# Schedule of the attention phase: the projection and decode work placed beside each attention unit, and the timing of the attention head-norm steps

A Trainium2 kernel in raw Bass, reviewed for correctness before it was run.

## The reference

~~~python
import math
import jax, jax.numpy as jnp
from jax import lax
import numpy as np
D_MODEL = 1024
BATCH = 1
SEQ = 512
DEPTH = 1
DEC_BATCH = 8
DEC_SEQ = 1
PAST_LEN = 256
PAGE_SIZE = 128
N_META = 16
MIX_WIDTH = D_MODEL
H_M = 4
D_V_M = MIX_WIDTH // 2 // H_M
D_QK_M = D_V_M // 2
H_DA = 4
D_V_DA = MIX_WIDTH // 2 // H_DA
D_QK_DA = D_V_DA // 2
CHUNK = 128
Q_BLOCK = 128
N_GROUPS = 4
EXPERTS_PER_GROUP = 8
N_EXPERTS = N_GROUPS * EXPERTS_PER_GROUP
TOP_K_IN_GROUP = 2
D_EXPERT = D_MODEL // 4
EPS = 1e-6
FORGET_BIAS = 3.0
PROJ_SIZES = (H_M * D_QK_M, H_M * D_QK_M, H_M * D_V_M, H_M * D_V_M, H_M, H_M,
              H_DA * 2 * D_QK_DA, H_DA * 2 * D_QK_DA, H_DA * D_V_DA)
PROJ_WIDTH = sum(PROJ_SIZES)
kernel_name = 'hymba_mlstm_diffattn_hmoe_step'
def split_points():
    return tuple(int(o) for o in np.cumsum(PROJ_SIZES)[:-1])
def rms_norm(x, g):
    x32 = x.astype(jnp.float32)
    return x32 * lax.rsqrt(jnp.mean(x32 * x32, axis=-1, keepdims=True) + EPS) * g.astype(jnp.float32)
def split_maps(rows):
    r = rows.reshape(rows.shape[0], rows.shape[1], H_DA, 2, D_QK_DA)
    return r[:, :, :, 0].transpose(0, 2, 1, 3), r[:, :, :, 1].transpose(0, 2, 1, 3)
def mixer_inputs(x, g, w_in, b_gates):
    B, T = x.shape[0], x.shape[1]
    h = rms_norm(x, g).astype(x.dtype)
    p = h @ w_in
    mq, mk, mv, mo, mi, mf, dq, dk, dv = jnp.split(p, split_points(), axis=-1)
    def heads(a, hd):
        return a.reshape(B, T, -1, hd).transpose(0, 2, 1, 3).astype(jnp.float32)
    q = heads(mq, D_QK_M)
    k = heads(mk, D_QK_M) * (D_QK_M ** -0.5)
    v = heads(mv, D_V_M)
    gates = jnp.concatenate([mi, mf], axis=-1).astype(jnp.float32) + b_gates.astype(jnp.float32)
    ig = gates[..., :H_M].transpose(0, 2, 1)
    lf = jax.nn.log_sigmoid(gates[..., H_M:]).transpose(0, 2, 1)
    k_rows = dk.reshape(B, T, H_DA, 2 * D_QK_DA)
    v_rows = dv.reshape(B, T, H_DA, D_V_DA)
    q1, q2 = split_maps(dq.reshape(B, T, H_DA, 2 * D_QK_DA))
    return (q, k, v, ig, lf), mo, q1, q2, k_rows, v_rows
def mlstm_chunk(state, xs):
    C, n, m = state
    q, k, v, ig, lf = xs
    L = q.shape[2]
    b = jnp.cumsum(lf, axis=-1)
    causal = jnp.arange(L)[:, None] >= jnp.arange(L)[None, :]
    log_w = jnp.where(causal, b[..., :, None] - b[..., None, :] + ig[..., None, :], -jnp.inf)
    log_inter = b + m[..., None]
    m_row = jnp.maximum(log_inter, jnp.max(log_w, axis=-1))
    w_intra = jnp.exp(log_w - m_row[..., None])
    w_inter = jnp.exp(log_inter - m_row)
    s = jnp.einsum('bhtd,bhsd->bhts', q, k) * w_intra
    num = jnp.einsum('bhts,bhsv->bhtv', s, v) + w_inter[..., None] * jnp.einsum('bhvd,bhtd->bhtv', C, q)
    den = jnp.sum(s, axis=-1) + w_inter * jnp.einsum('bhd,bhtd->bht', n, q)
    h = num / jnp.maximum(jnp.abs(den), jnp.exp(-m_row))[..., None]
    b_last = b[..., -1]
    log_ws = b_last[..., None] - b + ig
    m_new = jnp.maximum(m + b_last, jnp.max(log_ws, axis=-1))
    ws = jnp.exp(log_ws - m_new[..., None])
    wc = jnp.exp(m + b_last - m_new)
    C_new = wc[..., None, None] * C + jnp.einsum('bhs,bhsv,bhsd->bhvd', ws, v, k)
    n_new = wc[..., None] * n + jnp.einsum('bhs,bhsd->bhd', ws, k)
    return (C_new, n_new, m_new), h
def mlstm_prompt(q, k, v, ig, lf):
    B, H = q.shape[0], q.shape[1]
    init = (jnp.zeros((B, H, D_V_M, D_QK_M), jnp.float32),
            jnp.zeros((B, H, D_QK_M), jnp.float32),
            jnp.zeros((B, H), jnp.float32))
    st, h_meta = mlstm_chunk(init, tuple(a[:, :, :N_META] for a in (q, k, v, ig, lf)))
    n_chunks = SEQ // CHUNK
    def to_chunks(a):
        r = a[:, :, N_META:]
        return jnp.moveaxis(r.reshape(B, H, n_chunks, CHUNK, *r.shape[3:]), 2, 0)
    st, h_real = lax.scan(mlstm_chunk, st, tuple(to_chunks(a) for a in (q, k, v, ig, lf)))
    h_real = jnp.moveaxis(h_real, 0, 2).reshape(B, H, SEQ, D_V_M)
    return jnp.concatenate([h_meta, h_real], axis=2), st
def diff_attn(q1, q2, k1, k2, v, q_pos, k_pos, lam):
    scale = D_QK_DA ** -0.5
    mask = k_pos[None, :] <= q_pos[:, None]
    s1 = jnp.einsum('bhqd,bhkd->bhqk', q1, k1).astype(jnp.float32) * scale
    s2 = jnp.einsum('bhqd,bhkd->bhqk', q2, k2).astype(jnp.float32) * scale
    a1 = jax.nn.softmax(jnp.where(mask, s1, -jnp.inf), axis=-1)
    a2 = jax.nn.softmax(jnp.where(mask, s2, -jnp.inf), axis=-1)
    return jnp.einsum('bhqk,bhkv->bhqv', a1 - lam * a2, v)
def diff_attn_prompt(q1, q2, k1, k2, v, lam):
    B, H = q1.shape[0], q1.shape[1]
    T = N_META + SEQ
    k_pos = jnp.arange(T)
    out_meta = diff_attn(q1[:, :, :N_META], q2[:, :, :N_META], k1[:, :, :N_META], k2[:, :, :N_META],
                         v[:, :, :N_META], jnp.arange(N_META), jnp.arange(N_META), lam)
    n_blocks = SEQ // Q_BLOCK
    def to_blocks(a):
        return jnp.moveaxis(a[:, :, N_META:].reshape(B, H, n_blocks, Q_BLOCK, D_QK_DA), 2, 0)
    starts = N_META + jnp.arange(n_blocks) * Q_BLOCK
    def one_block(args):
        q1b, q2b, start = args
        return diff_attn(q1b, q2b, k1, k2, v, start + jnp.arange(Q_BLOCK), k_pos, lam)
    out_real = lax.map(one_block, (to_blocks(q1), to_blocks(q2), starts))
    out_real = jnp.moveaxis(out_real, 0, 2).reshape(B, H, SEQ, D_V_DA)
    return jnp.concatenate([out_meta, out_real], axis=2)
def mixer_output(h_m, mo, a, g_m, g_da, lam_init, w_out, dtype):
    B, T = mo.shape[0], mo.shape[1]
    hm = rms_norm(h_m, g_m).transpose(0, 2, 1, 3).reshape(B, T, H_M * D_V_M) * jax.nn.sigmoid(mo.astype(jnp.float32))
    ha = (rms_norm(a, g_da) * (1.0 - lam_init)).transpose(0, 2, 1, 3).reshape(B, T, H_DA * D_V_DA)
    return jnp.concatenate([hm, ha], axis=-1).astype(dtype) @ w_out
def moe_ffn(h, w_group, b_group, w_router, b_router, w_gate, w_up, w_down):
    N = h.shape[0]
    g_probs = jax.nn.softmax((h @ w_group).astype(jnp.float32) + b_group.astype(jnp.float32), axis=-1)
    g_idx = jnp.argmax(g_probs, axis=-1)
    g_p = jnp.max(g_probs, axis=-1, keepdims=True)
    e_logits = ((h @ w_router).astype(jnp.float32) + b_router.astype(jnp.float32)).reshape(N, N_GROUPS, EXPERTS_PER_GROUP)
    e_in = jnp.einsum('ng,nge->ne', jax.nn.one_hot(g_idx, N_GROUPS, dtype=jnp.float32), e_logits)
    top_v, top_i = lax.top_k(e_in, TOP_K_IN_GROUP)
    top_p = jax.nn.softmax(top_v, axis=-1) * g_p
    expert_id = g_idx[:, None] * EXPERTS_PER_GROUP + top_i
    gates = jnp.sum(jax.nn.one_hot(expert_id, N_EXPERTS, dtype=jnp.float32) * top_p[..., None], axis=1)
    y = jnp.zeros((N, h.shape[1]), jnp.float32)
    for e in range(N_EXPERTS):
        act = jax.nn.silu(h @ w_gate[e]) * (h @ w_up[e])
        y = y + gates[:, e:e + 1] * (act @ w_down[e]).astype(jnp.float32)
    return y.astype(h.dtype)
def setup_inputs(seed: int = 0) -> dict:
    key = jax.random.key(seed)
    ks = jax.random.split(key, 32)
    n_pages = PAST_LEN // PAGE_SIZE
    n_pool = (DEC_BATCH * n_pages * 5) // 4
    nrm = jax.random.normal
    f32 = jnp.float32
    page_table = jax.random.permutation(ks[7], n_pool)[:DEC_BATCH * n_pages].reshape(DEC_BATCH, n_pages).astype(jnp.int32)
    b_gates = jnp.concatenate([0.1 * nrm(ks[11], (DEPTH, H_M), f32),
                               FORGET_BIAS + 0.5 * nrm(ks[12], (DEPTH, H_M), f32)], axis=-1)
    return {
        'x_prompt': nrm(ks[0], (BATCH, SEQ, D_MODEL), f32),
        'x_sample': nrm(ks[1], (DEC_BATCH, DEC_SEQ, D_MODEL), f32),
        'cache_k': nrm(ks[2], (DEPTH, n_pool, PAGE_SIZE, H_DA, 2 * D_QK_DA), f32),
        'cache_v': nrm(ks[3], (DEPTH, n_pool, PAGE_SIZE, H_DA, D_V_DA), f32),
        'state_C': nrm(ks[4], (DEPTH, DEC_BATCH, H_M, D_V_M, D_QK_M), f32),
        'state_n': nrm(ks[5], (DEPTH, DEC_BATCH, H_M, D_QK_M), f32),
        'state_m': nrm(ks[6], (DEPTH, DEC_BATCH, H_M), f32),
        'page_table': page_table,
        'meta_tokens': nrm(ks[8], (N_META, D_MODEL), f32),
        'norm_mix': 1.0 + 0.02 * nrm(ks[9], (DEPTH, D_MODEL), f32),
        'w_in': nrm(ks[10], (DEPTH, D_MODEL, PROJ_WIDTH), f32) * D_MODEL ** -0.5,
        'b_gates': b_gates,
        'head_norm_m': 1.0 + 0.02 * nrm(ks[13], (DEPTH, D_V_M), f32),
        'lambda_q1': 0.1 * nrm(ks[14], (DEPTH, D_QK_DA), f32),
        'lambda_k1': 0.1 * nrm(ks[15], (DEPTH, D_QK_DA), f32),
        'lambda_q2': 0.1 * nrm(ks[16], (DEPTH, D_QK_DA), f32),
        'lambda_k2': 0.1 * nrm(ks[17], (DEPTH, D_QK_DA), f32),
        'head_norm_da': 1.0 + 0.02 * nrm(ks[18], (DEPTH, D_V_DA), f32),
        'w_out': nrm(ks[19], (DEPTH, MIX_WIDTH, D_MODEL), f32) * MIX_WIDTH ** -0.5,
        'norm_ffn': 1.0 + 0.02 * nrm(ks[20], (DEPTH, D_MODEL), f32),
        'w_group': nrm(ks[21], (DEPTH, D_MODEL, N_GROUPS), f32) * D_MODEL ** -0.5,
        'b_group': 0.01 * nrm(ks[22], (DEPTH, N_GROUPS), f32),
        'w_router': nrm(ks[23], (DEPTH, D_MODEL, N_EXPERTS), f32) * D_MODEL ** -0.5,
        'b_router': 0.01 * nrm(ks[24], (DEPTH, N_EXPERTS), f32),
        'w_gate_e': nrm(ks[25], (DEPTH, N_EXPERTS, D_MODEL, D_EXPERT), f32) * D_MODEL ** -0.5,
        'w_up_e': nrm(ks[26], (DEPTH, N_EXPERTS, D_MODEL, D_EXPERT), f32) * D_MODEL ** -0.5,
        'w_down_e': nrm(ks[27], (DEPTH, N_EXPERTS, D_EXPERT, D_MODEL), f32) * D_EXPERT ** -0.5,
        'norm_final': 1.0 + 0.02 * nrm(ks[28], (D_MODEL,), f32),
    }
def reference(x_prompt, x_sample, cache_k, cache_v, state_C, state_n, state_m, page_table,
              meta_tokens, norm_mix, w_in, b_gates, head_norm_m, lambda_q1, lambda_k1, lambda_q2,
              lambda_k2, head_norm_da, w_out, norm_ffn, w_group, b_group, w_router, b_router,
              w_gate_e, w_up_e, w_down_e, norm_final):
    T = N_META + SEQ
    xp = jnp.concatenate([jnp.broadcast_to(meta_tokens.astype(x_prompt.dtype)[None], (BATCH, N_META, D_MODEL)), x_prompt], axis=1)
    xs = x_sample
    kp_l, vp_l, Cp_l, np_l, mp_l = [], [], [], [], []
    ks_l, vs_l, Cs_l, ns_l, ms_l = [], [], [], [], []
    for l in range(DEPTH):
        lam_init = 0.8 - 0.6 * math.exp(-0.3 * l)
        lam = (jnp.exp(jnp.sum(lambda_q1[l].astype(jnp.float32) * lambda_k1[l].astype(jnp.float32)))
               - jnp.exp(jnp.sum(lambda_q2[l].astype(jnp.float32) * lambda_k2[l].astype(jnp.float32))) + lam_init)
        m_in, mo_p, q1p, q2p, kr_p, vr_p = mixer_inputs(xp, norm_mix[l], w_in[l], b_gates[l])
        hm_p, (C_p, n_p, m_p) = mlstm_prompt(*m_in)
        k1p, k2p = split_maps(kr_p)
        a_p = diff_attn_prompt(q1p, q2p, k1p, k2p, vr_p.transpose(0, 2, 1, 3).astype(jnp.float32), lam)
        xp = xp + mixer_output(hm_p, mo_p, a_p, head_norm_m[l], head_norm_da[l], lam_init, w_out[l], xp.dtype)
        m_in_s, mo_s, q1s, q2s, kr_s, vr_s = mixer_inputs(xs, norm_mix[l], w_in[l], b_gates[l])
        st0 = (state_C[l].astype(jnp.float32), state_n[l].astype(jnp.float32), state_m[l].astype(jnp.float32))
        (C_s, n_s, m_s), hm_s = mlstm_chunk(st0, m_in_s)
        k_past = cache_k[l][page_table].reshape(DEC_BATCH, PAST_LEN, H_DA, 2 * D_QK_DA)
        v_past = cache_v[l][page_table].reshape(DEC_BATCH, PAST_LEN, H_DA, D_V_DA)
        k_all = jnp.concatenate([k_past, kr_s.astype(k_past.dtype)], axis=1)
        v_all = jnp.concatenate([v_past, vr_s.astype(v_past.dtype)], axis=1)
        k1s, k2s = split_maps(k_all)
        a_s = diff_attn(q1s, q2s, k1s, k2s, v_all.transpose(0, 2, 1, 3).astype(jnp.float32),
                        PAST_LEN + jnp.arange(DEC_SEQ), jnp.arange(PAST_LEN + DEC_SEQ), lam)
        xs = xs + mixer_output(hm_s, mo_s, a_s, head_norm_m[l], head_norm_da[l], lam_init, w_out[l], xs.dtype)
        hp = rms_norm(xp, norm_ffn[l]).astype(xp.dtype).reshape(BATCH * T, D_MODEL)
        hs = rms_norm(xs, norm_ffn[l]).astype(xs.dtype).reshape(DEC_BATCH * DEC_SEQ, D_MODEL)
        y = moe_ffn(jnp.concatenate([hp, hs], axis=0), w_group[l], b_group[l], w_router[l], b_router[l],
                    w_gate_e[l], w_up_e[l], w_down_e[l])
        xp = xp + y[:BATCH * T].reshape(BATCH, T, D_MODEL)
        xs = xs + y[BATCH * T:].reshape(DEC_BATCH, DEC_SEQ, D_MODEL)
        kp_l.append(kr_p.astype(cache_k.dtype)); vp_l.append(vr_p.astype(cache_v.dtype))
        Cp_l.append(C_p.astype(state_C.dtype)); np_l.append(n_p.astype(state_n.dtype)); mp_l.append(m_p.astype(state_m.dtype))
        ks_l.append(kr_s.astype(cache_k.dtype)); vs_l.append(vr_s.astype(cache_v.dtype))
        Cs_l.append(C_s.astype(state_C.dtype)); ns_l.append(n_s.astype(state_n.dtype)); ms_l.append(m_s.astype(state_m.dtype))
    y_prompt = rms_norm(xp, norm_final)[:, N_META:].astype(x_prompt.dtype)
    y_sample = rms_norm(xs, norm_final).astype(x_sample.dtype)
    return (y_prompt, y_sample,
            jnp.stack(kp_l), jnp.stack(vp_l), jnp.stack(Cp_l), jnp.stack(np_l), jnp.stack(mp_l),
            jnp.stack(ks_l), jnp.stack(vs_l), jnp.stack(Cs_l), jnp.stack(ns_l), jnp.stack(ms_l))
_drawn_inputs = setup_inputs
def setup_inputs(seed=0):
    import zlib
    import numpy as np
    out = dict(_drawn_inputs(seed))
    spreads = {}
    factors = {'head_norm_m': 12.229,
     'head_norm_da': 8.634,
     'b_group': 3.101,
     'norm_final': 7.442,
     'lambda_q1': 5.78,
     'norm_ffn': 4.344,
     'b_router': 7.302}
    for name, (base, spread) in spreads.items():
        noise = np.random.default_rng([zlib.crc32(name.encode()), seed]).standard_normal(out[name].shape)
        drawn = base * np.exp(spread * noise) if base else spread * noise
        out[name] = __import__('jax').numpy.asarray(drawn.astype(out[name].dtype))
    for name, factor in factors.items():
        out[name] = (out[name] * factor).astype(out[name].dtype)
    return out
~~~

## The kernel before

This version passed the check below.

Parts that the change does not touch are left out, as marked.

~~~python
import math
from contextlib import ExitStack
import concourse.bass as bass
from concourse import mybir
D = 1024
SEQ = 512
NMETA = 16
NDEC = 8
PAST = 256
PAGE = 128
NPAGES = PAST // PAGE
NPOOL = 20
H = 4
DQ = 64
DV = 128
NEXP = 32
NGRP = 4
EPG = NEXP // NGRP
DE = 256
KC = D // 128
FC = DE // 128
EPS = 1e-6
LAM_INIT = 0.8 - 0.6 * math.exp(-0.3 * 0)
NT = SEQ // 128
# ... lines 25 to 27 left out
TOK = SEQ + N4
NTILES = NT + 1
SLOTS = 64
PAIRS = NEXP // 2
ASSIGN = 2 * (SEQ + NMETA + NDEC)
XBLOCKS = (ASSIGN - 1) // SLOTS
XPAIRS = (XBLOCKS + 1) // 2 + 1
XBLOCKS = 2 * XPAIRS
XROW = NEXP * SLOTS
DUMP = XROW + XBLOCKS * SLOTS
GROWS = DUMP + 256
SECOND = 1024
assert TOK <= SECOND
NPAIRS = GROWS // 128
NOROW = 1 << 20
NOROOM = 4096
MAXQ = (SEQ + NMETA + NDEC) // SLOTS
STATIC = PAIRS + 1
LASTLY = (T4, 0, 1, 2, 3)
NSETS = 3
EARLY = NSETS
FULL = 10
TURNS = [(n, n) for n in range(FULL + 1)] + [(FULL, PAIRS)] + [(n, n) for n in range(FULL + 1, PAIRS)]
STATIC = len(TURNS)
LAST = {n: i for i, (n, c) in enumerate(TURNS)}
W_COLS = dict(mqk=0, mv=512, mo=1024, gates=1536, dq=1544, dk=2056, dv=2568)
BLOCKS = ["dv", "dq", "dk", "mqk", "mv", "mo", "wo0", "wo1"]
PROJ = BLOCKS[:6]
FEATURE = ("dq", "dk", "mqk")
UNITS = [(j, h) for j in (4, 0, 1, 2, 3) for h in range(H)]
def nrows(j):
    return 128 if j < NT else N4
def col(j):
    return 128 * j
def schedule():
    order = [("xt", 0), ("xt", 1)]
    for m in range(NT):
        order += [("acc", "dv", m)] + ([("xt", m + 2)] if m + 2 < NTILES else [])
    order += [("small", "dv")]
    def block(b):
        items = [("acc", b, m) for m in range(4)] + [("small", b)]
        if b != "dv" and b != "mo":
            items += [("ft", b)]
        if b == "dk":
            items += [("tok", "dk", j) for j in range(NT)]
        if b == "mqk":
            items += [("tok", "mk", j) for j in range(NT)]
        return items
    dk = block("dk")
    order += block("dq") + [("gates",)]
    for m in range(4):
        order += [dk[m], ("decscore", 2 * m), ("decscore", 2 * m + 1)] + ([("rowexp",)] if m == 1 else [])
    order += dk[4:] + [("rows",)]
    mqk, mv, mo = block("mqk"), block("mv"), block("mo")
    back = [("rct",)] + mqk[:1] + [("decsm",)] + mqk[1:] + [("dect",)] + mv[:1] + [("decmix",)] + mv[1:3] + [("decmix2",)]
    back += mv[3:4] + [("decsel",)] + mv[4:] + mo[:2]
    halves = lambda items: [part for i in items for part in ([("pre",) + i[1:], i] if i[0] == "acc" else [i])]
    back = halves(back)
    work = {"pre": 4, "acc": 4, "small": 4, "decmix": 3, "decmix2": 3}
    done, selected = 0, False
    total = sum(work.get(i[0], 1) for i in back)
    whole, normed, prev = [], None, None
    for n, u in enumerate(UNITS):
        if prev:
            order.append(("tp",) + prev)
        order.append(("qk",) + u)
        if normed is not None:
            order.append(("ona", normed))
        while back and (n == len(UNITS) - 1 or done + work.get(back[0][0], 1) / 2 < total * (n + 1) / len(UNITS)):
            done += work.get(back[0][0], 1)
            selected |= back[0][0] == "decsel"
            order.append(back.pop(0))
        if normed is not None:
            order.append(("oa", normed))
            normed = None
        if prev:
            order.append(("pv",) + prev)
            whole += [prev[0]] if prev[1] == H - 1 else []
        if selected and whole and n < len(UNITS) - 1:
            normed = whole.pop(0)
            order.append(("hsa", normed))
        prev = u
    inner = tuple(i[1] for i in order if i[0] == "hsa")
    outer = [j for j in range(NTILES) if j not in inner]
    fill = iter(halves(mo[2:4]) + mo[4:] + [("wa", j, half) for j in range(NT) for half in range(2)] + [("wa", T4, 0)])
    more = lambda: [next(fill)]
    sig = iter([("sig", j, half) for j in range(NTILES) for half in range(2)])
    gate = lambda: [next(sig)]
    norm = lambda kind: [(kind, j) for j in outer]
    order += [("decay", 0)] + more() + [("tp",) + prev, ("mqk_s", 0)] + more() + [("pv",) + prev] + norm("hsa")
    order += [("decay", 1), ("mpa", 0)] + gate() + more() + [("mqk_s", 1)] + norm("ona") + more() + [("mpb", 0), ("decay", 2)]
    order += norm("oa") + gate() + more() + [("mpa", 1)] + gate() + more() + [("mqk_s", 2)] + gate() + more()
    order += [("mpb", 1), ("decay", 3), ("mdec1",)] + more() + [("mpa", 2)] + gate() + more() + [("mqk_s", 3), ("wsk",)] + more()
    order += [("mpb", 2)] + gate() + more() + [("mpa", 3)] + gate() + more() + [("mdec2",), ("mpb", 3)] + more()
    order += [("hs", 0), ("hs", 1)] + gate() + [("on", 0)] + gate() + [("hs", 2), ("on", 1), ("cfin",)] + more()
    order += gate() + [("ot", 0)]
    assert not list(fill) and not list(sig)
    for j in range(NTILES):
        order += [(k, j + d) for k, d in (("hs", 3), ("on", 2), ("ot", 1)) if j + d < NTILES]
        norm = [("rt", j - 1), ("xn", j - 1)] if j else []
        order += norm + [("wo", j, 0)] if j == T4 else [("wo", j, 0)] + norm
        order += [("wo", j, 1)] if j < T4 else []
        order += [("logit", j - 1)] if j else []
        order += [("mdec3",)] if j == 2 else []
    order += [("rt", T4), ("xn", T4), ("logit", T4), ("rank",), ("invert",), ("order",), ("weights",)]
    return order
ORDER = schedule()
def small_bank(b):
    return "a0" if b == "mo" else "t"
def last_half(item):
    return item[0] == "wo" and (item[2] == 1 or item[1] == T4)
def banks_of(item):
    kind = item[0]
    if kind == "xt":
        return ("Sa",) if item[1] % 2 == 0 else ("Sb",)
    if kind == "acc":
        return ("a%d" % (item[2] % 2),)
    if kind in ("wo", "wa"):
        return ("a%d" % item[2],)
    if kind == "small":
        return (small_bank(item[1]),)
    if kind == "tp":
        return ("t", "m") if item[1] < NT else ("m",)
    if kind == "tok":
        return ("pt"[item[2] % 2],)
    if kind == "rt":
        return ("Sb" if item[1] < T4 else "Sa",)
    return {"ot": ("Sa",), "gates": ("t", "p"), "ft": ("p",),
            "rct": ("t",), "decsm": ("t",), "dect": ("p",), "decmix": ("t",), "decmix2": ("p",), "decsel": ("t",), "qk": ("Sa", "Sb"), "pv": ("p",),
            "mqk_s": ("Sa", "Sb"), "mpa": ("t",), "mpb": ("p",), "oa": ("t",), "mdec2": ("t",), "cfin": ("t",),
            "logit": ("t",), "rank": ("p",), "invert": ("t",)}.get(kind, ())
def fillings():
    count, nth = {}, {}
    for item in ORDER:
        for b in banks_of(item):
            region = b.rstrip("2")
            nth[item, b] = count.get(region, 0)
            count[region] = count.get(region, 0) + 1
    return nth, count
NTH, TOTAL = fillings()
NCONST = 15
NFIN = 5
def counted(match, base=0):
    return {item: base + n + 1 for n, item in enumerate(i for i in ORDER if match(i))}
RSQ = counted(lambda i: i[0] in ("hsa", "hs") or last_half(i), NTILES)
SUMS = counted(lambda i: i[0] in ("hsa", "hs"))
NORMED = counted(lambda i: i[0] in ("ona", "on"))
INNER = [i for i in ORDER[:ORDER.index(("decay", 0))] if i[0] == "hsa"]
OFF = [0, 512, 896, 1152]
def build(nc, x_prompt, x_sample, cache_k, cache_v, state_C, state_n, state_m, page_table, meta_tokens,
# ... lines 178 to 182 left out
    ALU, ACT, AX = mybir.AluOpType, mybir.ActivationFunctionType, mybir.AxisListType
    ctx = ExitStack()
    with ctx:
        def sb(name, shape, dt=f32):
            return ctx.enter_context(nc.sbuf_tensor(name, shape, dt))
        def sem(name):
            return ctx.enter_context(nc.semaphore(name))
        def dram(name, shape):
            return nc.dram_tensor(name, shape, f32, kind="Internal").ap()
# ... lines 192 to 199 left out
        XHT = sb("XHT", [128, 2 * NTILES * D + KC * TOK])
        X = XHT[:, 0:NTILES * D].rearrange("p (j d) -> p j d", d=D)
        HO = XHT[:, NTILES * D:2 * NTILES * D].rearrange("p (j d) -> p j d", d=D)
        hT = XHT[:, 2 * NTILES * D:].rearrange("p (k t) -> p k t", t=TOK)
        WS = sb("WS", [128, 18432])
        FT = sb("FT", [128, 12 * TOK])
        DVt = sb("DVt", [128, NTILES, H * DV])
        MVA = sb("MVA", [128, NTILES, H, DV + 1])
        MO = sb("MO", [128, NTILES, H * DV])
        MK = sb("MK", [128, NTILES, H * DQ])
# ... lines 210 to 222 left out
        RC = sb("RC", [128, NTILES, 68])
# ... lines 224 to 252 left out
        mqkT = FT[:, 8 * TOK:12 * TOK].rearrange("p (m t) -> p m t", t=TOK)
        feat = {"dq": dqT, "dk": dkT, "mqk": mqkT}
        hn = [HO[:, 0, :], HO[:, 1, :]]
        tokst = [HO[:, n // 2, 512 * (n % 2):512 * (n % 2) + 512] for n in range(6)]
        blkslot = [WS[:, 4096 * s:4096 * (s + 1)].rearrange("p (k n) -> p k n", n=512) for s in range(3)]
        SC = WS[:, 12288:18432]
        GB = SC[:, 0:H * TOK].rearrange("p (h t) -> p h t", t=TOK)
        WTs = [(SC[:, o:o + 1280], SC[0:NMETA, o + 1280:o + 1280 + TOK]) for o in (2208, 4040)]
        P2 = [SC[:, o:o + 2 * 528].rearrange("p (m s) -> p m s", m=2) for o in (2208, 4040)]
        AT = SC[:, 5096:5096 + 640].rearrange("p (b t) -> p b t", t=128)
        R = SC[:, 4040:4040 + TOK]
# ... lines 264 to 276 left out
        QB = WS[:, 10240:10240 + 2048].rearrange("p (b d) -> p b d", d=DQ)
        dvflat = DVt[:, :, :].rearrange("p a b -> p (a b)")
        sqd, junk2 = dvflat[:, 0:D], dvflat[:, D:2 * D]
        bank = [ctx.enter_context(nc.psum_tensor("bank%d" % n, [128, 512], f32)) for n in (0, 1)]
        Sps = ctx.enter_context(nc.psum_tensor("scores", [128, 2, 1024], f32))
        pt_, pp_ = (ctx.enter_context(nc.psum_tensor(n, [128, 512], f32)) for n in ("bank_t", "bank_p"))
        PS = {"a0": bank[0], "a1": bank[1], "t": pt_, "p": pp_, "m": Sps[:, 1, 896:1024]}
# ... lines 284 to 347 left out
        XG = [DVt[:, 0:2, :].rearrange("p a b -> p (a b)"), DVt[:, 2:4, :].rearrange("p a b -> p (a b)")]
        mvflat = MVA[:, :, :, :].rearrange("p a b c -> p (a b c)")
        YO = [mvflat[:, 0:D], mvflat[:, D:2 * D]]
        hflat = XHT[:, 2 * NTILES * D:]
        xT = [hflat[:, 2048 + 1024 * s:3072 + 1024 * s].rearrange("p (k t) -> p k t", t=128) for s in range(2)]
        SG = [dvflat[:, 2048 + 256 * s:2304 + 256 * s] for s in range(2)]
        AB = [mvflat[:, 2048 + 256 * s:2304 + 256 * s] for s in range(2)]
# ... lines 355 to 361 left out
        L = Lt[:, :, :]
# ... lines 363 to 369 left out
        MM = piece(96).bitcast(bf16)
# ... lines 371 to 374 left out
        GONE = piece(NPAIRS)
        CX = piece(32 * MAXQ)
# ... lines 377 to 399 left out
        TE = sb("TE", [1, XBLOCKS + 1], i32)
        TP = nold[0:1, 0, 0:NEXP].bitcast(i32)
        pw = sb("pw", [128, 2, NTILES])
        YG = [WS[:, 2 * D * j:2 * D * (j + 1)].rearrange("p (c d) -> p c d", c=2) for j in range(NTILES)]
# ... lines 404 to 408 left out
        def drained(eng, item, b):
            eng.wait_ge(freed[b.rstrip("2")], NTH[item, b] + 1)
        def reuse(eng, done, turns):
            if not (isinstance(turns, int) and turns == 0):
                eng.wait_ge(done, turns)
        def count(kind, *rest):
            n = 0
# ... lines 416 to 427 left out
        DEC = [(b, p) for b in range(NDEC) for p in range(NPAGES)]
        UIDX = {u: n for n, u in enumerate(UNITS)}
        block = ctx.enter_context(nc.Block())
        @block.sync
        def _(sp):
            small = [(gffn[:, :], norm_ffn[0].rearrange("(p k) -> p k", k=KC)),
                     (bgi[:, :], b_gates[0, 0:H].rearrange("(h a) -> h a", a=1)),
                     (bgf[:, :], b_gates[0, H:2 * H].rearrange("(h a) -> h a", a=1)),
# ... lines 436 to 442 left out
                     (dr[S0:N4, 0:4], state_m[0])]
            small += [(lamv[:, n, :], v[0].partition_broadcast(128))
                      for n, v in enumerate((lambda_q1, lambda_k1, lambda_q2, lambda_k2))]
            def load_x(j):
                sp.dma_start(X[:, j, :], x_prompt[0, 128 * j:128 * (j + 1), :]).then_inc(x_in[j], 16)
# ... lines 448 to 470 left out
            sp.wait_ge(dr_zeroed, 1)
            assert len(small) == NCONST
            for dst, src in small:
                sp.dma_start(dst, src, allow_slow_non_contiguous=True).then_inc(const_in, 16)
            load_block(2)
            for item in ORDER:
                kind = item[0]
                if kind == "small" and PROJ.index(item[1]) + 3 < len(BLOCKS):
                    load_block(PROJ.index(item[1]) + 3)
                if kind == "small":
                    drained(sp, item, small_bank(item[1]))
                    if item[1] == "dq":
                        sp.dma_start(dec_q, tokst[0][S0:N4]).then_inc(dq_out, 16)
                        sp.wait_ge(dq_out, 16)
                        for b in range(len(qring)):
                            sp.dma_start(qring[b], dec_q[b].partition_broadcast(128)).then_inc(q_in[b], 16)
                    elif item[1] == "dk":
# ... lines 488 to 496 left out
                    elif item[1] == "dv":
# ... lines 498 to 502 left out
                        sp.dma_start(v_sample[0, :, 0].rearrange("t h d -> t (h d)"),
                                     DVt[S0:N4, T4, :]).then_inc(v_out, 16)
                    elif item[1] == "mqk":
                        sp.dma_start(dec_mq, MQ4[S0:N4]).then_inc(dm_out, 16)
                        sp.dma_start(dec_mk, MK[S0:N4, T4, :]).then_inc(dm_out, 16)
                elif kind == "decscore" and item[1] + len(qring) < NDEC:
                    b = item[1]
                    sp.wait_ge(page_used, NPAGES * (b + 1))
                    sp.dma_start(qring[b], dec_q[b + len(qring)].partition_broadcast(128)).then_inc(q_in[b], 16)
                elif kind == "tok":
                    name, j = item[1:]
                    if name == "dk":
# ... lines 515 to 522 left out
                elif kind == "rows":
                    sp.wait_ge(g_out, 16)
                    sp.wait_ge(squares, NTILES)
                    sp.dma_start(GB, g_rows.rearrange("h t -> (h t)").partition_broadcast(128)
                                 .rearrange("p (h t) -> p h t", t=TOK)).then_inc(g_in, 16)
                elif kind == "dect":
                    sp.wait_ge(dec_coef, 1)
                    sp.dma_start(dec_ps.rearrange("(r a) -> r a", a=1), Sq[:, PAST:PAST + 1],
# ... lines 531 to 565 left out
                elif kind == "xn":
# ... lines 567 to 571 left out
                    if j == 3:
# ... lines 573 to 575 left out
                        down(3, 3)
                elif kind == "ot" and item[1] == 0:
                    after(sp, ("mpb", H - 1), "p")
                    after(sp, ("wa", T4, 0), "a0")
# ... lines 580 to 582 left out
                elif kind == "cfin":
# ... lines 584 to 587 left out
                    sp.dma_start(gfin, norm_final.partition_broadcast(128)).then_inc(gfin_in, 16)
            sp.wait_ge(block_used, len(BLOCKS))
            gate(2, 2)
            gate(3, 3)
# ... lines 592 to 642 left out
            for j in range(NT):
                for c in range(2):
                    sp.dma_start(YG[j][:, c], src[128 * j:128 * (j + 1), c]).then_inc((x_back, y_in)[c][j], 16)
            for n, j in enumerate(LASTLY):
                if j < NT:
                    for half in range(2):
# ... lines 649 to 658 left out
        def _(pool):
# ... lines 660 to 726 left out
            pool.wait_ge(pages_ready, 1)
            for n, (b, p) in enumerate(DEC):
                if n >= 4:
                    pool.wait_ge(page_used, n - 3)
                gather(kring[n % 4], cache_k, b, p, page_in[n % 4])
                if n == 3:
                    decode_masks()
            for n, (b, p) in enumerate(DEC):
                if n < 4:
                    pool.wait_ge(page_used, n + 13)
# ... lines 737 to 742 left out
            for item in ORDER:
                kind = item[0]
                if kind == "decay":
# ... lines 746 to 754 left out
                    pool.wait_ge(decay_masked, h + 1)
                elif kind in ("hsa", "hs"):
                    j = item[1]
                    n = nrows(j)
                    heads = slice(4, 8) if kind == "hsa" else slice(0, 4)
                    rsqrt(rr8[0:n, j, heads], ss8[0:n, j, heads], DV, sums_ready, SUMS[item])
                elif last_half(item):
# ... lines 762 to 766 left out
            def fetch(i):
# ... lines 768 to 773 left out
                pool.indirect_dma_start(XG[s], None, tok_rows,
                                        bass.IndirectOffsetOnAxis(ap=slot_ids[:, c, 0:1].bitcast(u32), axis=0),
                                        bounds_check=TOK - 1, oob_is_err=False).then_inc(xg_in[s], 16)
            def store(i):
                s = i % 2
# ... lines 779 to 781 left out
                pool.indirect_dma_start(out_rows, bass.IndirectOffsetOnAxis(ap=slot_ids[:, c, 1:2].bitcast(u32), axis=0),
                                        YO[s], None, bounds_check=2 * SECOND - 1, oob_is_err=False).then_inc(y_out[s], 16)
            for i in range(3):
                fetch(i)
# ... lines 786 to 798 left out
            def further_pair(i):
# ... lines 800 to 802 left out
                pool.indirect_dma_start(XG[0], None, tok_rows,
                                        bass.IndirectOffsetOnAxis(ap=row_ids[:, :].bitcast(u32), axis=0),
                                        bounds_check=TOK - 1, oob_is_err=False).then_inc(xg_in[0], 16)
                pool.wait_ge(y0, y_due)
                pool.wait_ge(y1, y_due)
# ... lines 808 to 811 left out
                pool.indirect_dma_start(out_rows, bass.IndirectOffsetOnAxis(ap=out_ids[:, :].bitcast(u32), axis=0),
                                        YO[0], None, bounds_check=2 * SECOND - 1, oob_is_err=False).then_inc(y_out[0], 16)
                pool.wait_ge(y_out[0], out_due)
                pool.reg_add(out_due, out_due, 16)
            more = further_blocks(pool)
            further(pool, more, further_pair)
            pool.nop().then_inc(all_out, 1)
            for k, j in enumerate(LASTLY):
                n = nrows(j)
                rsqrt(rr[0:n, 10 + j:11 + j], ss[0:n, 10 + j:11 + j], D, fsq, k + 1)
        @block.scalar
        def _(act):
# ... lines 824 to 843 left out
            for item in ORDER:
                kind = item[0]
                if kind == "gates":
# ... lines 847 to 856 left out
                    act.activation(rE[:, :], rE[:, :], ACT.Ln, bias=1.0).then_inc(rows_ln, 1)
                elif kind == "acc":
                    b, m = item[1:]
                    after(act, item, "a%d" % (m % 2))
                    src = PS["a%d" % (m % 2)]
                    if b in FEATURE:
                        scale = DQ ** -0.5 if b == "dq" or (b == "mqk" and m >= 2) else 1.0
                        ins = copy(feat[b][:, m, 0:512], src[:, :], scale)
                    elif b == "dv":
                        ins = copy(DVt[:, m, :], src[:, :])
                    elif b == "mv":
                        if m == 0:
                            act.wait_ge(page_used, len(DEC))
                        ins = copy(MVA[:, m, :, 0:DV], src[:, :].rearrange("p (h d) -> p h d", d=DV))
                    else:
                        if m == 0:
                            after(act, ("decsel",), "t")
                        ins = act.activation(MO[:, m, :], src[:, :], ACT.Exp, scale=-1.0)
                    ins.then_inc(freed["a%d" % (m % 2)], 1)
                elif kind == "small":
                    b = item[1]
                    r = small_bank(b)
                    after(act, item, r)
                    for u in range(2):
# ... lines 881 to 884 left out
                        elif b == "dk":
                            ins = copy(tokst[1][0:N4, cols], src)
                        elif b == "mqk":
                            ins = copy(MK[0:N4, T4, :], src, DQ ** -0.5) if u else copy(MQ4, src)
                        elif b == "dv":
                            ins = copy(DVt[0:N4, T4, cols], src)
                        elif b == "mv":
                            ins = copy(MVA[0:N4, T4, 2 * u:2 * u + 2, 0:DV], src.rearrange("p (h d) -> p h d", d=DV))
                        else:
                            ins = act.activation(MO[0:N4, T4, cols], src, ACT.Exp, scale=-1.0)
                    ins.then_inc(freed[r], 1)
                elif kind == "ft":
                    b = item[1]
                    after(act, item, "p")
                    src = PS["p"][:, 0:4 * N4].rearrange("p (m t) -> p m t", t=N4)
                    copy(vT4[:, :, :] if b == "mv" else feat[b][:, :, 512:TOK], src).then_inc(freed["p"], 1)
                elif kind == "tok":
                    name, j = item[1:]
                    r = "pt"[j % 2]
# ... lines 904 to 909 left out
                elif kind == "rowexp":
# ... lines 911 to 915 left out
                    act.activation(lam[:, 2:4], lam[:, 0:2], ACT.Exp).then_inc(lam_exp, 1)
                elif kind == "rct":
                    after(act, item, "t")
                    copy(RC[:, 0:NT, :], PS["t"][:, 0:NT * 68].rearrange("p (j r) -> p j r", r=68))
                    copy(RC[0:N4, T4, :], PS["t"][0:N4, NT * 68:NTILES * 68]).then_inc(freed["t"], 1)
                elif kind == "decsm":
                    act.wait_ge(dec_max, 1)
                    act.activation(Sq[:, 0:PAST + 1], Sq[:, 0:PAST + 1], ACT.Exp, bias=dcol[:, 1:2],
                                   accum_out=dcol[:, 2:3]).then_inc(dec_exp, 1)
                elif kind == "qk":
# ... lines 926 to 930 left out
                    P = P2[u % 2]
# ... lines 932 to 972 left out
                elif kind == "cfin":
                    after(act, item, "t")
                    copy(cfin, PS["t"][:, 0:H * DQ].rearrange("p (h d) -> p h d", d=DQ))
                    copy(nfin, PS["t"][0:1, 256:512]).then_inc(freed["t"], 1)
                elif kind in ("hsa", "hs"):
                    j = item[1]
                    n = nrows(j)
                    if SUMS[item] > 1:
                        act.wait_ge(sums_ready, SUMS[item] - 1)
                    if kind == "hsa":
                        drained(act, ("pv", j, H - 1), "p")
                        drained(act, ("decsel",), "t")
                        after(act, ("decmix2",), "p")
                    else:
                        drained(act, ("mpa", H - 1), "t")
# ... lines 988 to 990 left out
                    else:
                        drained(act, ("pv",) + UNITS[-1], "p")
                        act.wait_ge(v_out, 16 * 6)
                        junk_rows = sqd[0:n, 0:512]
                    first = 4 if kind == "hsa" else 0
                    for u in range(4):
                        c = slice(DV * (first + u), DV * (first + u + 1))
                        ins = act.activation(junk_rows[:, DV * u:DV * (u + 1)], HO[0:n, j, c], ACT.Square,
                                             accum_out=ss8[0:n, j, first + u:first + u + 1])
                    ins.then_inc(sums_ready, 1)
                elif kind == "oa":
                    j = item[1]
                    n = nrows(j)
# ... lines 1004 to 1051 left out
            further(act, further_blocks(act), further_pair)
            for k, j in enumerate(LASTLY):
                n = nrows(j)
                act.wait_ge(x2_ready, k + 1)
# ... lines 1056 to 1060 left out
        def _(dve):
# ... lines 1062 to 1071 left out
            def transposed(item, src_banks, g, j):
                n = nrows(j)
                for half in range(2):
                    b, src = src_banks[half]
                    if b is not None:
                        after(dve, item, b)
                    o = hT[:, 4 * half:4 * half + 4, col(j):col(j) + n]
                    s_ = src[:, :].rearrange("p (k t) -> p k t", t=128)[:, :, 0:n]
                    if g is None:
                        ins = v.tensor_copy(o, s_)
                    else:
# ... lines 1083 to 1092 left out
            def decode_state(kind, item):
                r8 = slice(S0, N4)
                ig, lf = RC[r8, T4, 0:4], RC[r8, T4, 32:36]
                if kind == "mdec1":
# ... lines 1097 to 1102 left out
                    v.nop().then_inc(dw_made, 1)
                    drained(dve, ("small", "mqk"), "t")
                    q = MQ4[r8].rearrange("p (h d) -> p h d", d=DQ)
                    k = MK[r8, T4, :].rearrange("p (h d) -> p h d", d=DQ)
# ... lines 1107 to 1136 left out
                elif kind == "mdec3":
                    dve.wait_ge(dw_in, 16)
                    dve.wait_ge(kb_in, 16)
                    dve.wait_ge(pad_ready, 1)
                    drained(dve, ("ft", "mv"), "p")
                    link(v.tensor_tensor(cq[:, :].rearrange("p (b h) -> p b h", h=H),
                                         vT4[:, :, S0:N4].rearrange("p h b -> p b h"),
# ... lines 1144 to 1147 left out
                elif kind == "wsk":
                    drained(dve, ("tok", "mk", NT - 1), "pt"[(NT - 1) % 2])
                    for j in range(NTILES):
                        n = 128 if j < NT else NMETA
# ... lines 1152 to 1155 left out
                else:
                    j, half = item[1:]
                    n = nrows(j)
                    drained(dve, ("acc", "mo", j) if j < NT else ("small", "mo"), "a%d" % (j % 2) if j < NT else small_bank("mo"))
                    mo = MO[0:n, j, 256 * half:256 * half + 256]
                    link(v.tensor_scalar(mo, mo, 1.0, None, ALU.add))
                    link(v.reciprocal(mo, mo))
                    mo = mo.rearrange("p (h d) -> p h d", d=DV)
                    link(v.tensor_tensor(mo, mo, gm[0:n, None, :].to_broadcast([n, 2, DV]), ALU.mult))
            def mask_products(b, m, dst):
                dve.wait_ge(sel_made, 1)
# ... lines 1167 to 1191 left out
            for item in ORDER:
# ... lines 1193 to 1244 left out
                elif kind == "decscore":
                    b = item[1]
                    nq = len(qring)
                    dve.wait_ge(q_in[b % nq], 16 * (b // nq + 1))
                    for p in range(NPAGES):
# ... lines 1250 to 1254 left out
                    if b == NDEC - 1:
                        dve.wait_ge(page_used, len(DEC))
                        link(v.memset(MVA[:, :, :, DV:DV + 1], 1.0))
                elif kind == "decsm":
                    dve.wait_ge(qk64_in, 32)
                    link(v.tensor_tensor(qk64[:, 0, :], qk64[:, 0, :], qk64[:, 1, :], ALU.mult))
# ... lines 1261 to 1268 left out
                    v.tensor_scalar(Sq[:, 0:PAST + 1], Sq[:, 0:PAST + 1], dcol[:, 3:4], None, ALU.mult).then_inc(dec_coef, 1)
                elif kind == "dect":
                    after(dve, item, "p")
                    v.tensor_reduce(Wd[:, :, :], PS["p"][:, 0:128].rearrange("p (a r m) -> p a r m", a=NPAGES, m=2),
                                    AX.X, ALU.add).then_inc(freed["p"], 1)
                elif kind == "decmix":
                    mask_products("t", mask1, kring[4])
                elif kind == "decmix2":
                    mask_products("p", mask2, kring[0])
                elif kind == "decsel":
                    dve.wait_ge(decps_in, 16)
                    link(v.tensor_reduce(dr[S0:N4, 48:52], dr[S0:N4, 40:48].rearrange("p (h m) -> p h m", m=2), AX.X, ALU.add))
                    drained(dve, ("small", "dv"), "t")
                    dve.wait_ge(tok_out, 16 * 6)
                    after(dve, item, "t")
# ... lines 1284 to 1288 left out
                elif kind == "qk":
# ... lines 1290 to 1294 left out
                    P = P2[u % 2]
# ... lines 1296 to 1317 left out
                elif kind in ("mpa", "mpb"):
                    h = item[1]
                    if item == ("mpa", 0):
                        dve.wait_ge(sums_ready, len(INNER))
                    b = "t" if kind == "mpa" else "p"
                    after(dve, item, b)
# ... lines 1324 to 1339 left out
                elif kind in ("mdec1", "mdec2", "mdec3", "wsk", "sig"):
                    decode_state(kind, item)
                elif kind in ("ona", "on"):
                    j = item[1]
                    n = nrows(j)
                    att = kind == "ona"
                    dve.wait_ge(rsq, RSQ["hsa" if att else "hs", j])
                    ho = HO[0:n, j, 512:1024] if att else HO[0:n, j, 0:512]
                    hd = ho.rearrange("p (u d) -> p u d", d=DV)
# ... lines 1349 to 1432 left out
                elif kind == "invert":
# ... lines 1434 to 1438 left out
                    v.nop().then_inc(freed["t"], 1)
                elif kind == "order":
                    cnt = R192[:, 160:192]
                    one32, extra, key, key2, top, incl, below, rest, xin, xs, pos, d1, d2, q, u_ = e32
# ... lines 1443 to 1565 left out
            further(dve, further_blocks(dve), further_pair)
            for k, j in enumerate(LASTLY):
                r = slice(0, 128) if j < NT else slice(S0, N4)
                dve.wait_ge(x_back[j], 32)
# ... lines 1570 to 1582 left out
        def _(pe):
            def transpose_rows(rows, item, j):
                n = nrows(j)
                names = banks_of(item)
                for half in range(2):
                    b = names[min(half, len(names) - 1)]
                    if half == 0 or len(names) == 2:
                        before(pe, item, b)
                    dst = bank[half][:, :] if len(names) == 2 else Sps[:, b == "Sb", 512 * half:512 * half + 512]
                    for k in range(4):
                        mm = pe.transpose(dst[:, 128 * k:128 * k + n], rows[0:n, 4 * half + k:D:KC], ident[0:n, 0:n])
                    if len(names) == 2 or half == 1:
                        mm.then_inc(filled[b], 1)
            def find_rows(buffers, pairs):
# ... lines 1597 to 1615 left out
            for item in ORDER:
# ... lines 1617 to 1623 left out
                elif kind == "gates":
# ... lines 1625 to 1627 left out
                    for b, c0, c1_ in (("t", 0, 512), ("p", 512, TOK)):
# ... lines 1629 to 1631 left out
                        mm.then_inc(filled[b], 1)
                elif kind in ("acc", "pre"):
                    b, m = item[1:]
                    kind = "post" if kind == "acc" and ("pre", b, m) in ORDER else kind
                    ks = dict(acc=range(KC), pre=range(KC // 2), post=range(KC // 2, KC))[kind]
                    r = "a%d" % (m % 2)
                    n = BLOCKS.index(b)
                    w = blkslot[n % 3]
                    if m == 0 and kind != "post":
                        pe.wait_ge(block_in[n % 3], 16 * (n // 3 + 1))
                    if kind != "post":
                        before(pe, ("acc", b, m), r)
                    if b == "dv":
                        drained(pe, ("xt", m), banks_of(("xt", m))[0])
                    for k in ks:
# ... lines 1647 to 1649 left out
                        else:
                            mm = pe.matmul(PS[r][:, :], hT[:, k, 128 * m:128 * (m + 1)], w[:, k, :],
                                           start=(k == 0), stop=(k == KC - 1))
                    if kind != "pre":
                        mm.then_inc(filled[r], 1)
                elif kind == "small":
                    b = item[1]
                    w = blkslot[BLOCKS.index(b) % 3]
# ... lines 1658 to 1667 left out
                    pe.nop().then_inc(block_used, 1)
                elif kind == "ft":
                    b = item[1]
                    drained(pe, ("small", b), "t")
                    before(pe, item, "p")
                    for m in range(4):
                        cols = slice(128 * m, 128 * m + 128)
                        src = (MVA[0:N4, T4, m, 0:DV] if b == "mv" else tokst[0][0:N4, cols] if b == "dq" else
                               tokst[1][0:N4, cols] if b == "dk" else MQ4[:, cols] if m < 2 else
                               MK[0:N4, T4, 128 * (m - 2):128 * (m - 1)])
                        mm = pe.transpose(PS["p"][:, N4 * m:N4 * (m + 1)], src, ident[0:N4, 0:N4])
                    mm.then_inc(filled["p"], 1)
                elif kind == "tok":
                    name, j = item[1:]
                    b, m0 = ("dk", 0) if name == "dk" else ("mqk", 2)
                    if j == 0:
                        drained(pe, ("acc", b, 2), "a0")
# ... lines 1685 to 1700 left out
                elif kind == "decsm":
                    pe.wait_ge(page_used, len(DEC))
                    before(pe, item, "t")
                    for p in range(NPAGES):
# ... lines 1705 to 1744 left out
                elif kind == "tp":
                    j, h = item[1:]
                    n = 128 if j < NT else NMETA
                    P = P2[UIDX[j, h] % 2]
# ... lines 1749 to 1813 left out
                elif kind == "oa":
                    j = item[1]
                    n = nrows(j)
                    pe.wait_ge(ho_ready, NORMED["ona", j])
                    before(pe, item, "t")
                    for k in range(4):
# ... lines 1820 to 1904 left out
            def gate_up(gu, rows, w, due):
                for g, (loaded, done) in enumerate(((gate_in, gate_filled), (up_in, gu_filled))):
                    pe.wait_ge(loaded[w // 2], due)
                    for k in range(KC):
                        for u in range(2):
                            mm = pe.matmul(gu[64 * u:64 * u + 64, DE * g:DE * g + DE], rows[:, k, 64 * u:64 * u + 64],
                                           Wgu[w + u][:, g, k, :], start=(k == 0), stop=(k == KC - 1))
                    mm.then_inc(done, 1)
            def turned(src):
                for f in range(FC):
# ... lines 1915 to 1977 left out
_INS = ["x_prompt", "x_sample", "cache_k", "cache_v", "state_C", "state_n", "state_m", "page_table", "meta_tokens",
# ... lines 1979 to 1981 left out
_OUTS = [(1, SEQ, D), (NDEC, 1, D), (1, 1, NMETA + SEQ, H, 2 * DQ), (1, 1, NMETA + SEQ, H, DV), (1, 1, H, DV, DQ),
         (1, 1, H, DQ), (1, 1, H), (1, NDEC, 1, H, 2 * DQ), (1, NDEC, 1, H, DV), (1, NDEC, H, DV, DQ),
         (1, NDEC, H, DQ), (1, NDEC, H)]
def kernel(**inputs):
# ... lines 1986 to 1990 left out
    for name in _INS:
        a = _np.ascontiguousarray(inputs[name])
        arrays["in_" + name] = a
        args.append(nc.dram_tensor("in_" + name, a.shape, mybir.dt.from_np(a.dtype), kind="ExternalInput").ap())
    for i, shape in enumerate(_OUTS):
        args.append(nc.dram_tensor("out_%d" % i, shape, mybir.dt.float32, kind="ExternalOutput").ap())
# ... lines 1997 to 2000 left out
~~~

## The change

The greedy placement of the remaining projection, transpose and decode steps is replaced by an explicit table, `beside`, that assigns each of the 20 attention units a fixed piece of work. The head-norm chain of a finished token tile is spread over three units (`hsa`, then `ona`, then `oa`), so that no engine waits at once for the previous step. Prompt tiles may start their head norm as soon as their last `pv` is issued, and only the tile with the decode rows waits for `decsel`.

~~~diff
--- before.py
+++ after.py
@@ -78,36 +78,38 @@
     for m in range(4):
         order += [dk[m], ("decscore", 2 * m), ("decscore", 2 * m + 1)] + ([("rowexp",)] if m == 1 else [])
     order += dk[4:] + [("rows",)]
     mqk, mv, mo = block("mqk"), block("mv"), block("mo")
-    back = [("rct",)] + mqk[:1] + [("decsm",)] + mqk[1:] + [("dect",)] + mv[:1] + [("decmix",)] + mv[1:3] + [("decmix2",)]
-    back += mv[3:4] + [("decsel",)] + mv[4:] + mo[:2]
     halves = lambda items: [part for i in items for part in ([("pre",) + i[1:], i] if i[0] == "acc" else [i])]
-    back = halves(back)
-    work = {"pre": 4, "acc": 4, "small": 4, "decmix": 3, "decmix2": 3}
-    done, selected = 0, False
-    total = sum(work.get(i[0], 1) for i in back)
-    whole, normed, prev = [], None, None
-    for n, u in enumerate(UNITS):
+    a, b, c = halves(mqk[:4]), halves(mv[:4]), halves(mo[:2])
+    small = {m[4][1]: [m[4]] for m in (mqk, mv)}
+    ft = {m[5][1]: [m[5]] for m in (mqk, mv)}
+    tok = [[i] for i in mqk[6:]]
+    beside = [[("rct",)] + a[:1], a[1:2] + [("decsm",)], a[2:3], a[3:4], a[4:5], a[5:6], a[6:7], a[7:] + small["mqk"],
+              b[:1] + ft["mqk"] + tok[0], b[1:2] + tok[1] + tok[2], b[2:3] + tok[3] + [("dect",)], b[3:4],
+              [("decmix",)] + b[4:5], b[5:6], [("decmix2",)] + b[6:7], b[7:] + [("decsel",)],
+              c[:1] + small["mv"], c[1:2] + ft["mv"], c[2:3], c[3:]]
+    whole, summed, normed, prev = [], None, None, None
+    for u, work in zip(UNITS, beside):
         if prev:
             order.append(("tp",) + prev)
         order.append(("qk",) + u)
-        if normed is not None:
-            order.append(("ona", normed))
-        while back and (n == len(UNITS) - 1 or done + work.get(back[0][0], 1) / 2 < total * (n + 1) / len(UNITS)):
-            done += work.get(back[0][0], 1)
-            selected |= back[0][0] == "decsel"
-            order.append(back.pop(0))
+        if summed is not None:
+            order.append(("ona", summed))
+        order += work
         if normed is not None:
             order.append(("oa", normed))
-            normed = None
+        normed, summed = summed, None
         if prev:
             order.append(("pv",) + prev)
             whole += [prev[0]] if prev[1] == H - 1 else []
-        if selected and whole and n < len(UNITS) - 1:
-            normed = whole.pop(0)
-            order.append(("hsa", normed))
+        ready = [j for j in whole if j != T4 or ("decsel",) in order]
+        if ready and u != UNITS[-1]:
+            summed = ready[0]
+            whole.remove(summed)
+            order.append(("hsa", summed))
         prev = u
+    order += [("oa", normed)] if normed is not None else []
     inner = tuple(i[1] for i in order if i[0] == "hsa")
     outer = [j for j in range(NTILES) if j not in inner]
     fill = iter(halves(mo[2:4]) + mo[4:] + [("wa", j, half) for j in range(NT) for half in range(2)] + [("wa", T4, 0)])
     more = lambda: [next(fill)]
~~~

## The check

The check is the build for the chip, then a run in the instruction-level simulator with its race detector on. The run must end, and the outputs must be finite and agree with the reference within bounds. The ways it can end:

A. it passes
B. a data race: two accesses to the same memory (SBUF, PSUM or DRAM) that nothing orders, a PSUM bank conflict among them
C. a semaphore race: a wait that different increments can meet, or an increment or clear that is not ordered with a wait and can change what the wait sees
D. deadlock or hang: instructions wait on each other for ever, whether the build finds the cycle, the simulator stops, or the run times out
E. NaN or inf turns up in an output or on the way
F. wrong values: finite, but they differ from the reference by more than the check allows
G. a read of memory that was never written or still holds another tile's data, or an access out of bounds
H. the build refuses the kernel: no space, an operand or instruction that the hardware rules do not allow, or a check of the builder such as low-precision accumulation
I. the chip stops the program with an error

## The review, before the run

**The new order.** `UNITS` has 20 entries (j = 4, 0, 1, 2, 3 by four heads) and `beside` has 20 lists, so `zip` drops nothing. All `mqk` and `mv` items and the first two `mo` blocks appear once. `fill` still yields 14 items and `sig` 10, and the calls of `more()` and `gate()` are unchanged, so the assertion holds.

Head norms by unit index n:
- n=8, unit (1,0): `pv` of (0,3) completes tile 0, `ready` is [0], and `("hsa", 0)` is appended.
- n=9: `ona 0`. n=10: `oa 0`.
- n=12: `hsa 1`. n=14: `oa 1`.
- n=15: `decsel`, then `hsa 4`. n=16: `hsa 2`.

`inner` is (0, 1, 4, 2) and `outer` is [3]. The trailing `oa` append is not needed, since `oa 2` lands at n=18.

**Counts that follow the order.** `NTH`, `RSQ`, `SUMS`, `NORMED` and `INNER` are derived from `ORDER`, so bank turns and semaphore targets renumber themselves. Each `pre` precedes its `acc` on the same bank, with no other user of that bank between. `ft mqk`, `tok` and `dect` between `pre` and `acc` use only t and p. `ft mqk` follows `small mqk`, `tok 0` follows `acc mqk 2`, and `decmix`, `decmix2`, `decsel` stay in sequence. Weight slots are still gated by `block_used`.

**Waits that name a fixed item.** These do not move with the schedule. A wait on an item later in `ORDER` is safe only if that item can finish without the waiting engine. ScalarE's branch for `hsa` reads:

`drained(act, ("pv", j, H - 1), "p")`
`drained(act, ("decsel",), "t")`
`after(act, ("decmix2",), "p")`

The last two of these waits are the same for every j. In the old schedule `hsa` was emitted only once `selected` was true, so `decsel` and `decmix2` always lay behind it. Now `hsa 0` is at n=8, `decmix2` at n=14 and `decsel` at n=15. The exemption `j != T4` was added in the schedule, but ScalarE has no matching condition.

**Can `decsel` finish while ScalarE waits?** `drained` waits for `freed["t"] >= NTH[decsel, "t"] + 1`. The t turns after `hsa 0` up to that point are:
- n=9: tp(1,0), tok 1.
- n=10: tp(1,1), tok 3, oa 0.
- n=11: tp(1,2). n=12: tp(1,3), decmix. n=13: tp(2,0).
- n=14: tp(2,1), oa 1. n=15: tp(2,2), decsel.

That is 13 more releases, and `oa 0` is one of them. On TensorE, `oa 0` begins with `pe.wait_ge(ho_ready, NORMED["ona", j])`. VectorE's `ona 0` waits for `rsq` at `RSQ["hsa", 0]`. GpSimd's `rsqrt(..., sums_ready, SUMS[item])` waits for the increment that ScalarE makes at the end of `hsa 0`. The cycle closes: `hsa 0` → `decsel` → `oa 0` → `ona 0` → `rsq` → `hsa 0`.

Independent blocks confirm it. ScalarE also owns the copy of `acc mv 0` out of a0 at n=9, and TensorE needs that bank for `pre mv 2` at n=12. TensorE therefore cannot reach `decmix2` or `decsel`. No other engine can supply these increments.

**Other risks.** `mpa 0` waits for `sums_ready >= 4`, which matches `INNER`, but it is never reached. Before n=8 the relative order of tp, qk and pv and of the decode steps is as before, so an earlier race is unlikely. Numerics and operand shapes are untouched.

**Least trusted place:** the unconditional `drained(act, ("decsel",), "t")` and `after(act, ("decmix2",), "p")` in ScalarE's `hsa` branch, against the new `ready` filter.

Chances: A 2%, B 2%, C 1%, D 92%, E 0.5%, F 1%, G 0.5%, H 0.5%, I 0.5%.

Forecast: D

## The result

The version deadlocked.

~~~text
DeadlockException: Deadlock detected!
simulate(): machine quiescent with 13 timeline(s) still parked — deadlock:
  core 0 I-1098: parked on SemWait { wait: SyncWait { sync_type: semaphore, id: 172, ant_name: Some("vpage_used"), wait_mode: sem_ge_imm, wait_value: Some(1), wait_reg: None }, receive_overhead_ns: 8 }
  core 0 I-136: parked on SemWait { wait: SyncWait { sync_type: semaphore, id: 131, ant_name: Some("block_used"), wait_mode: sem_ge_imm, wait_value: Some(5), wait_reg: None }, receive_overhead_ns: 0 }
  core 0 I-1686: parked on SemWait { wait: SyncWait { sync_type: semaphore, id: 111, ant_name: Some("freed_t"), wait_mode: sem_ge_imm, wait_value: Some(26), wait_reg: None }, receive_overhead_ns: 4 }
  core 0 I-2486: parked on SemWait { wait: SyncWait { sync_type: semaphore, id: 109, ant_name: Some("freed_Sa"), wait_mode: sem_ge_imm, wait_value: Some(13), wait_reg: None }, receive_overhead_ns: 11 }
  core 0 I-4020: parked on DeviceAcquire { device: Engine { engine: PE, component: WAIT_STAGE }, role: OTHER, parts: DeviceParts { mask: 65535, mode: 0 } }
  core 0 I-4020: parked on SemWait { wait: SyncWait { sync_type: semaphore, id: 111, ant_name: Some("freed_t"), wait_mode: sem_ge_imm, wait_value: Some(14), wait_reg: None }, receive_overhead_ns: 29 }
  core 0 I-4021: parked on DeviceAcquire { device: Engine { engine: PE, component: WAIT_STAGE }, role: OTHER, parts: DeviceParts { mask: 65535, mode: 0 } }
  core 0 I-4023: parked on DeviceAcquire { device: Engine { engine: PE, component: WAIT_STAGE }, role: OTHER, parts: DeviceParts { mask: 65535, mode: 0 } }
  core 0 I-4024: parked on DeviceAcquire { device: Engine { engine: PE, component: WAIT_STAGE }, role: OTHER, parts: DeviceParts { mask: 65535, mode: 0 } }
  core 0 I-4027: parked on DeviceAcquire { device: Engine { engine: PE, component: WAIT_STAGE }, role: OTHER, parts: DeviceParts { mask: 65535, mode: 0 } }
  Core 0: ACT waits for DVE, DVE waits for ACT.
  The program has branches, so an instruction said to be still to come may never run.
  Core 0: ACT is stuck at I-1686 (EventSemaphore, just before kernel.py:1000): freed_t (Sem111) is 13 and must be >= 26. DVE I-2544 (TensorTensor, kernel.py:1170) would add 1, but comes 33 instructions after I-2486, where DVE is stuck; 33 more instructions would add to it.
  Core 0: DVE is stuck at I-2486 (EventSemaphore, just before kernel.py:1305): freed_Sa (Sem109) is 12 and must be >= 13. ACT I-1696 (Activation, kernel.py:934) would add 1, but comes 7 instructions after I-1686, where ACT is stuck; 20 more instructions would add to it.
[cut]
~~~

## The repair

A later version passed the same check. Against the failing version:

~~~diff
--- before.py
+++ after.py
@@ -96,22 +96,20 @@
         if summed is not None:
             order.append(("ona", summed))
         order += work
         if normed is not None:
             order.append(("oa", normed))
         normed, summed = summed, None
         if prev:
             order.append(("pv",) + prev)
             whole += [prev[0]] if prev[1] == H - 1 else []
-        ready = [j for j in whole if j != T4 or ("decsel",) in order]
-        if ready and u != UNITS[-1]:
-            summed = ready[0]
-            whole.remove(summed)
+        if ("decsel",) in order and whole and u != UNITS[-1]:
+            summed = whole.pop(0)
             order.append(("hsa", summed))
         prev = u
     order += [("oa", normed)] if normed is not None else []
     inner = tuple(i[1] for i in order if i[0] == "hsa")
     outer = [j for j in range(NTILES) if j not in inner]
     fill = iter(halves(mo[2:4]) + mo[4:] + [("wa", j, half) for j in range(NT) for half in range(2)] + [("wa", T4, 0)])
     more = lambda: [next(fill)]
     sig = iter([("sig", j, half) for j in range(NTILES) for half in range(2)])
     gate = lambda: [next(sig)]
~~~

## Why

**The cause.** The new selection puts a prompt tile's `hsa` into `ORDER` before `decsel`:

`ready = [j for j in whole if j != T4 or ("decsel",) in order]`

ScalarE's `hsa` branch still waits for the decode steps whatever `j` is:

`drained(act, ("decsel",), "t")`
`after(act, ("decmix2",), "p")`

Before the change, `if selected and whole and n < len(UNITS) - 1` kept every `hsa` of the unit loop behind `decsel`.

**Where it stops.** Number the units from n=0. Unit n=8 is (1,0). In that trip `pv` of (0,3) completes tile 0, `whole` is [4, 0], `ready` is [0], and `("hsa", 0)` is appended. `decsel` comes in trip n=15.

**The number 26.** The turns on bank t before `hsa 0` are:
- `small` of dv, dq and dk, `gates`, and two dk `tok` steps: 6.
- `rct` and `decsm`: 8.
- `tp` of (0,0), (0,1) and (0,2), `small mqk`, and `tp` of (0,3): 13.

From n=9 through `decsel` there are 13 more, so `NTH[decsel, "t"] + 1` is 26. The tool reports the same pair: "freed_t (Sem111) is 13 and must be >= 26", with ACT stopped just before its line 1000. The printed line numbers, shifted by the two lines the change adds, make that the `Square` activation of the `hsa`/`hs` branch.

**The cycle in code order.**
- ScalarE stands at `hsa 0`, the last item of n=8. Its activations for `qk` of n=9 come later in its program.
- VectorE is one trip further, in `qk` of n=9. It needs `freed_Sa` >= 13 and sees 12. Sa has three `xt` turns and then one per `qk`, so the thirteenth release belongs to n=9. The tool puts that release 7 instructions after ScalarE's stop.
- ScalarE waits for a count that needs VectorE's later work; the tool names an instruction 33 after VectorE's stop. VectorE waits for ScalarE's next `qk`. Neither moves.

TensorE waits for `freed_t` >= 14, the release of `tp (1,0)`. By order this is probably `tok` 1 in n=9, but the helper `before` and part of that branch are left out. The waits on `block_used` and `vpage_used` look like consequences.

**The repair.** The decisive line is

`if ("decsel",) in order and whole and u != UNITS[-1]:`

Now no tile gets `hsa` before `decsel` is in `ORDER`, so both ScalarE waits name earlier items. By count, `hsa` falls at n=15 (tile 4), 16 (0), 17 (1) and 18 (2). This removes the cycle and silences nothing, since the waits stay. `whole.pop(0)` only replaces the filtered choice and the `remove`. The unchanged trailing `oa` append, idle in the failing version, now emits `oa 2`.

**What stays open.** Making ScalarE's two waits conditional on `j == T4` would also break this cycle (not run). Whether that is safe cannot be told: the lines that would show which scratch rows the early head norms use are left out, and the waits may guard that scratch. The evidence also does not show whether the failing version has further faults past n=9.

## On a chip

The chip would hang too: the waits are ordinary semaphore waits whose increments lie behind each other on ScalarE and VectorE, and the skill page "Debugging Trainium Hangs" lists an unsatisfiable set of semaphore waits as a cause of hangs. The PSUM page of the Trainium skill says that both queues are strict FIFO, so neither engine can step past its wait. No chip run is shown.

## The review in hindsight

The forecast was right, and so was the place. The deciding step was to list the waits that name a fixed item and ask, for each, whether that item now lies later in `ORDER`. Its count of 13 further t releases after `hsa 0` matches the tool's 13 against 26.

One detail differs from the run, though the review's argument holds. The review closed the cycle through `oa 0`, `ona 0` and `rsq`, and backed it with TensorE needing a0 for `pre mv 2` at n=12. Both dependencies exist, but the engines stopped sooner. VectorE did not reach `ona 0`, because `("qk",) + u` is appended before it in trip n=9 and needs a release by ScalarE's later activation. TensorE stopped on `freed_t`, not on a0. Asking for each engine's very next dependence on the parked engine would have given the shorter cycle.

## What to carry to other kernels

When a schedule is reordered, list every wait that names a fixed step and check that this step still comes earlier in the common order. Counts derived from the order renumber themselves, but they do not show that a wait now points forward. If an exemption is added to the scheduler for some cases, look for the matching condition in each engine's branch. For a wait that points forward, see whether the target, or any step it depends on (earlier steps of the same engine included), needs a later instruction of the parked engine; if one does, it is a deadlock.
